# A change to a kernel

A Trainium2 kernel in raw Bass. Each change is traced through the code before it is run; then its result is given, and at the end why.

## The inputs

From the reference program:

~~~python
D_MODEL = 2048
BATCH = 1
SEQ = 512
DEPTH = 1
DEC_BATCH = 8
DEC_SEQ = 4
PAST_LEN = 2048
PAGE_SIZE = 128
N_HEADS = 8
HEAD_DIM = 128
ATTN_WIDTH = N_HEADS * HEAD_DIM
N_KV_HEADS = 2
GROUP = N_HEADS // N_KV_HEADS
KV_WIDTH = N_KV_HEADS * HEAD_DIM
IDX_HEADS = 16
IDX_DIM = 64
TOPK_MAX = 256
QBLOCK = 128
ROPE_THETA = 10000.0
CONV_WIDTH = D_MODEL - ATTN_WIDTH
CONV_KERNEL = 31
D_FF = -(-8 * D_MODEL // (3 * 256)) * 256
EPS = 1e-6
SPLIT_SIZES = (ATTN_WIDTH, KV_WIDTH, KV_WIDTH, IDX_HEADS * IDX_DIM, IDX_DIM, IDX_HEADS, 2 * CONV_WIDTH)
IN_WIDTH = sum(SPLIT_SIZES)
kernel_name = 'dsa_conformer_hybrid_step'
_gather_rows = jax.vmap(lambda rows, idx: rows[idx])
_drawn_inputs = setup_inputs
def setup_inputs(seed: int = 0) -> dict:
    key = jax.random.key(seed)
    ks = jax.random.split(key, 20)
    f32 = jnp.float32
    n_pages = PAST_LEN // PAGE_SIZE
    n_pool = (DEC_BATCH * n_pages * 5) // 4
    def nrm(k, shape, s):
        return jax.random.normal(k, shape, f32) * s
    page_table = jax.random.permutation(ks[6], n_pool)[:DEC_BATCH * n_pages].reshape(DEC_BATCH, n_pages).astype(jnp.int32)
    return {
        'x_prompt': nrm(ks[0], (BATCH, SEQ, D_MODEL), 1.0),
        'x_sample': nrm(ks[1], (DEC_BATCH, DEC_SEQ, D_MODEL), 1.0),
        'cache_k': nrm(ks[2], (DEPTH, n_pool, PAGE_SIZE, N_KV_HEADS, HEAD_DIM), 1.0),
        'cache_v': nrm(ks[3], (DEPTH, n_pool, PAGE_SIZE, N_KV_HEADS, HEAD_DIM), 1.0),
        'cache_idx_k': nrm(ks[4], (DEPTH, n_pool, PAGE_SIZE, IDX_DIM), 1.0),
        'state_conv': nrm(ks[5], (DEPTH, DEC_BATCH, CONV_KERNEL - 1, CONV_WIDTH), 0.5),
        'page_table': page_table,
        'norm_attn': 1.0 + nrm(ks[7], (DEPTH, D_MODEL), 0.05),
        'w_in': nrm(ks[8], (DEPTH, D_MODEL, IN_WIDTH), D_MODEL ** -0.5),
        'conv_dw': nrm(ks[9], (DEPTH, CONV_KERNEL, CONV_WIDTH), CONV_KERNEL ** -0.5),
        'conv_dw_bias': nrm(ks[10], (DEPTH, CONV_WIDTH), 0.02),
        'conv_ln_g': 1.0 + nrm(ks[11], (DEPTH, CONV_WIDTH), 0.05),
        'conv_ln_b': nrm(ks[12], (DEPTH, CONV_WIDTH), 0.02),
        'w_out': nrm(ks[13], (DEPTH, D_MODEL, D_MODEL), D_MODEL ** -0.5),
        'norm_ffn': 1.0 + nrm(ks[14], (DEPTH, D_MODEL), 0.05),
        'w_gate': nrm(ks[15], (DEPTH, D_MODEL, D_FF), D_MODEL ** -0.5),
        'w_up': nrm(ks[16], (DEPTH, D_MODEL, D_FF), D_MODEL ** -0.5),
        'w_down': nrm(ks[17], (DEPTH, D_FF, D_MODEL), D_FF ** -0.5),
        'norm_final': 1.0 + nrm(ks[18], (D_MODEL,), 0.05),
    }
def setup_inputs(seed=0):
    import zlib
    import numpy as np
    out = dict(_drawn_inputs(seed))
    spreads = {}
    factors = {'conv_dw_bias': 3.185, 'conv_ln_b': 6.484}
    for name, (base, spread) in spreads.items():
        noise = np.random.default_rng([zlib.crc32(name.encode()), seed]).standard_normal(out[name].shape)
        drawn = base * np.exp(spread * noise) if base else spread * noise
        out[name] = __import__('jax').numpy.asarray(drawn.astype(out[name].dtype))
    for name, factor in factors.items():
        out[name] = (out[name] * factor).astype(out[name].dtype)
    return out
~~~

## The kernel

This version passes the check below. Parts that the changes do not touch are left out, as marked.

~~~python
from contextlib import ExitStack, contextmanager
import numpy as np
import concourse.bass as bass
from concourse import mybir
F32 = mybir.dt.float32
F32R = mybir.dt.float32r
BF16 = mybir.dt.bfloat16
I32 = mybir.dt.int32
ALU = mybir.AluOpType
ACT = mybir.ActivationFunctionType
AX = mybir.AxisListType
P = 128
D = 2048
SEQ = 512
B, T = 8, 4
NS = B * T
NT = SEQ + NS
HALF = NT // 2
KT = D // P
NH, NKV, HD = 8, 2, 128
GRP = NH // NKV
IH, ID = 16, 64
PAST, PAGE = 2048, 128
NPG = PAST // PAGE
CW_, CK = 1024, 31
CT = CW_ // P
DFF = 5632
EPS = 1e-6
KP_, KS_ = min(256, SEQ // 4), min(256, (PAST + T) // 4)
INVALID, TAKEN, MASKED = -3.0e38, -3.3e38, -1.0e30
ISCALE = float(ID) ** -0.5 * float(IH) ** -0.5
ASCALE = float(HD) ** -0.5
COL_Q, COL_K, COL_V, COL_QI, COL_KI = 0, 1024, 1280, 1536, 2560
COL_U = COL_KI + ID + IH
KIW = ID + IH
EARLY = 3
LATE = 8
NA = 10
ND = CK - NA
CN = ND + 1
RING = 4
IB = 4
SLOTS = 4
SPP = 2
UK = 8
CH, CJ = 4, 11
DK = (6, 5)
P_QI = 0
P_U = P_QI + 4
P_Q = P_U + 8
P_K = P_Q + 4
P_V = P_K + 1
P_OUT = P_V + 1
P_FFN = P_OUT + KT // 2
P_CH = CJ + KT // 2
P_ALL = P_FFN + CH * P_CH
M_U, M_OUT, M_ALL = 2 * P_U + 1, 2 * P_OUT + 1, 2 * P_ALL + 1
NCONST = 13
NSK = PAST + NS
SW = [P * (i + 1) for i in range(4)]
SO = [0, 0, 256, 640]
BO = [0, 128, 384, 768]
class Unit:
    def __init__(self, p, q):
        self.n = 4 * p + 2 + q
        self.slot = (2 + q) % RING
        self.fill = p + (2 + q) // RING + 1
        self.first = isinstance(p, int) and self.n < RING
class Chain:
    def __init__(self, eng, sem):
        self.eng, self.sem, self.n, self.reg = eng, sem, 0, 0
    def link(self, ins):
        ins.then_inc(self.sem, 1)
        self.n += 1
        self.eng.wait_ge(self.sem, self.n + self.reg)
    @contextmanager
    def loop(self, start, end, per):
        n0 = self.n
        with self.eng.Fori(start, end) as i:
            self.reg = per * (i - start)
            yield i
        assert self.n == n0 + per
        self.n, self.reg = n0 + per * (end - start), 0
def build(nc, a, o):
    with ExitStack() as ctx:
        def sem(name):
            return ctx.enter_context(nc.semaphore(name))
        base = -(-nc.sbuf_base // 32) * 32
        ctx.enter_context(nc.sbuf_tensor("fence", [P, 53194], F32))
        def at(name, shape, dt, offset):
            return nc.alloc_sbuf_tensor_at(name, shape, dt, offset=base + offset)
# ... lines 92 to 97 left out
        ident = at("ident", [P, P], F32, C0)
# ... lines 99 to 103 left out
        S0 = C0 + 2816
        qT = at("qT", [P, 8, NT], F32, S0)
        kT = at("kT", [P, NKV, NT], F32, S0 + 17408)
        vN = at("vN", [P, 5, 256], F32, S0 + 21760)
# ... lines 108 to 117 left out
        R0 = S0 + 62656
# ... lines 119 to 138 left out
        gbuf = at("gbuf", [P, SEQ + CK - 1 + B * (CK - 1 + T)], F32, R0)
# ... lines 140 to 145 left out
        cout = at("cout", [CK - 1 + NS, CW_], F32, S0 + 26880)
        tapS = at("tapS", [P, B, T, CK], F32, S0 + 17408)
        y2 = at("y2", [P, SEQ], F32, S0 + 21760)
        tap = at("tap", [P, 2, SEQ], F32, S0 + 49728)
        vT = at("vT", [P, NKV, NT], F32, S0 + 49728)
        kN = at("kN", [P, 5, 256], F32, S0 + 38848)
        mu = at("mu", [P, NT], F32, S0 + 21760)
        rl = at("rl", [P, NT], F32, S0 + 23936)
        sq = at("sq", [P, 2, NT], F32, S0 + 49728)
        pP = at("pP", [P, 3, SEQ], F32, S0 + 36672)
        pPT = at("pPT", [P, 2, 4, P], F32, S0 + 42816)
        pages = at("pages", [P, SLOTS, 4, 256], F32, R0)
        kpT = at("kpT", [P, 2, NKV, 512], F32, R0 + 16384)
        pS = at("pS", [P, NSK], F32, S0 + 36672)
        pST = at("pST", [P, 17, P], F32, S0 + 44992)
        h = at("h", [P, KT, NT], F32, S0)
        hidh = at("hidh", [P, CJ, NT], F32R, S0 + 34816)
        hidl = at("hidl", [P, CJ, NT], F32R, S0 + 58752)
        gt = at("gt", [P, NT], F32, S0 + 82688)
# ... lines 165 to 173 left out
        page = at("page", [P, B * NPG], I32, S0 + 35904)[64:65, :]
        m8 = at("m8", [P, 4, 8], F32, S0 + 36416)
        ps = ctx.enter_context(nc.psum_tensor("ps", [P, 8, 512], F32))
        s_raw = [sem(f"s_raw{i}") for i in range(RING)]
        s_hi, s_lo = sem("s_hi"), sem("s_lo")
        s_mm = sem("s_mm")
        s_ev = sem("s_ev")
        s_proj = sem("s_proj")
        s_const, s_cst = sem("s_const"), sem("s_cst")
        s_ct, s_cc = sem("s_ct"), sem("s_cc")
        s_xn = [sem("s_xn0"), sem("s_xn1")]
        s_xt, s_xe, s_xg, s_xh, s_xl = sem("s_xt"), sem("s_xe"), sem("s_xg"), sem("s_xh"), sem("s_xl")
        s_ssq = sem("s_ssq")
        s_sp = [sem("s_sp0"), sem("s_sp1")]
        s_rs, s_rd, s_rb, s_tab = sem("s_rs"), sem("s_rd"), sem("s_rb"), sem("s_tab")
        s_dve, s_pool = sem("s_dve"), sem("s_pool")
        s_wt, s_wtc = sem("s_wt"), sem("s_wtc")
        s_is, s_ir, s_ia = sem("s_is"), sem("s_ir"), sem("s_ia")
# ... lines 192 to 198 left out
        s_sg, s_conv, s_tg, s_tt, s_co = sem("s_sg"), sem("s_conv"), sem("s_tg"), sem("s_tt"), sem("s_co")
# ... lines 200 to 205 left out
                                                           ("l1", "yc", "sqd", "sqm", "l2", "sd", "yn", "yh"))
        s_mu, s_rl, s_ysl = sem("s_mu"), sem("s_rl"), sem("s_ysl")
        s_mix = sem("s_mix")
        s_qp = sem("s_qp")
        s_s, s_nm, s_p, s_pn, s_pt, s_pc, s_o, s_oh, s_ol = (sem("s_" + x) for x in
                                                             ("s", "nm", "p", "pn", "pt", "pc", "o", "oh", "ol"))
        s_pg = [sem(f"s_pg{i}") for i in range(SLOTS)]
        s_pgp = [sem(f"s_pgp{i}") for i in range(SLOTS)]
        s_chunk = sem("s_chunk")
        s_kca, s_kcd, s_ks = sem("s_kca"), sem("s_kcd"), sem("s_ks")
        s_gb, s_gm, s_gp, s_gn, s_gt, s_gc, s_gh, s_gl = (sem("s_g" + x) for x in "bmpntchl")
        s_xr = [sem("s_xr0"), sem("s_xr1")]
        s_h, s_sqh, s_sqs = sem("s_h"), sem("s_sqh"), sem("s_sqs")
        s_r2, s_r2s, s_r2d = sem("s_r2"), sem("s_r2s"), sem("s_r2d")
        s_n2h, s_n2 = sem("s_n2h"), sem("s_n2")
        s_silu, s_hm, s_hh, s_hid = sem("s_silu"), sem("s_hm"), sem("s_hh"), sem("s_hid")
        s_gf, s_yt, s_ys, s_yd = (sem("s_" + x) for x in ("gf", "yt", "ys", "yd"))
# ... lines 223 to 234 left out
        kc = a["cache_k"][0].rearrange("n s k d -> n s (k d)")
        vc = a["cache_v"][0].rearrange("n s k d -> n s (k d)")
        ic = a["cache_idx_k"][0]
        NPOOL = ic.shape[0]
        block = ctx.enter_context(nc.Block())
        def halves(ap):
            return ap.rearrange("p (h n) -> p h n", h=2)
        def tile_of(buf, j):
            return buf[:, bass.ds(j, 1), :].rearrange("p a (h n) -> p (a h) n", h=2)
        def acc(slot, p0=0, p1=P):
            return ps[p0:p1, 2 * slot:2 * slot + 2, 0:HALF]
        flat = ps[:, :, :].rearrange("p b n -> p (b n)")
        score_row = flat[:, 0:NSK]
        gs = gbuf[:, SEQ + CK - 1:].rearrange("p (b s) -> p b s", b=B)
        def row_banks(i):
            return flat[0:tok[i], D * (i % 2):D * (i % 2) + D]
        def pv_bank(kv):
            return ps[:, (7, 4)[kv], 0:4 * GRP * T].rearrange("p (b g t) -> p g b t", b=4, g=GRP)
        def mixed(x, kv, g):
            c0 = SEQ + 4 * T * g
            return x[:, GRP * kv:GRP * kv + GRP, c0:c0 + 4 * T].rearrange("p g (b t) -> p g b t", b=4)
        def rows_out(eng, dst, src, last, width, sem_done):
            eng.copy(dst[:, 0:4, :], src.rearrange("p (i d) -> p i d", i=4))
            eng.copy(dst[0:NS, 4, :], last).then_inc(sem_done, 1)
        def store_rows(eng, prompt, sample, src, sem_done):
            eng.dma_start(prompt.rearrange("(i p) d -> p i d", p=P), src[:, 0:4, :]).then_inc(sem_done, 16)
            eng.dma_start(sample, src[0:NS, 4, :]).then_inc(sem_done, 16)
        def index_pages(eng, b, g0, g1, landed):
            if b >= IB:
                eng.wait_ge(s_it, 2 * (b - IB + 1))
            with eng.Fori(g0, g1) as g:
                pg = eng.value_load(page[0:1, bass.ds(b * NPG + g, 1)], min_val=0, max_val=NPOOL - 1)
                eng.dma_start(idxN[:, b % IB, bass.ds(g, 1), :].rearrange("p a d -> p (a d)"),
                              ic[bass.ds(pg, 1), :, :].rearrange("a s d -> (a s) d")).then_inc(landed[b % IB], 16)
        def page_chunks(eng, k0, k1, landed):
            def chunks(src, n, p0, first):
                for s in range(SLOTS):
                    if not first:
                        eng.wait_ge(s_chunk, n + s - SLOTS + 1)
                    for k in range(k0, k1):
                        pg = eng.value_load(page[0:1, bass.ds(p0 + 4 * s + k, 1)], min_val=0, max_val=NPOOL - 1)
                        eng.dma_start(pages[:, s, k, :], src[bass.ds(pg, 1), :, :].rearrange("a s d -> (a s) d")
                                      ).then_inc(landed[s], 16)
            eng.wait_ge(s_page, 16)
            eng.wait_ge(s_mix, CT)
            for g in range(2):
                for v, src in enumerate((kc, vc)):
                    first = g == 0 and v == 0
                    if first:
                        chunks(src, 0, 0, True)
                    with eng.Fori(1 if first else 0, 16 // SLOTS) as r:
                        chunks(src, 32 * g + 16 * v + SLOTS * r, 64 * g + 4 * SLOTS * r, False)
        @block.sync
        def _(sp):
            def load(u, src, k=UK, cols=P):
                if not u.first:
                    sp.wait_ge(s_lo, u.n - RING + 1)
                sp.dma_start(raw[:, u.slot, 0:k, 0:cols], src).then_inc(s_raw[u.slot], 16)
            def col(w, c, hf):
                return w[:, UK * hf:UK * hf + UK, bass.ds(c, P)]
# ... lines 295 to 309 left out
            def conv_input(i):
                for q in range(4):
                    load(Unit(P_U + i, q), col(w_in, COL_U + P * i + CW_ * (q // 2), q % 2))
# ... lines 313 to 320 left out
                    load(Unit(P_Q + i, q), col(w_in, COL_Q + 256 * i + P * (q // 2), q % 2))
            for q in range(8):
                load(Unit(P_K, q), col(w_in, COL_K + P * (q // 2), q % 2))
            def residual(i, s):
                sp.dma_start(xTr[:, s, :], xT_dram[:, bass.ds(2 * i + s, 1), :].rearrange("p a n -> p (a n)")
                             ).then_inc(s_xr[s], 16)
            for q in range(4):
                load(Unit(P_OUT, q), col(w_out, P * (q // 2), q % 2))
            page_chunks(sp, 0, SPP, s_pg)
            sp.wait_ge(s_sp[0], 48)
            sp.wait_ge(s_sp[1], 32)
            sp.wait_ge(s_gl, 4)
            for s in range(2):
                residual(0, s)
            with sp.Fori(1, 8) as i:
                for q in range(4):
                    load(Unit(P_OUT + i, q), col(w_out, 256 * i + P * (q // 2), q % 2))
                    if q % 2:
                        sp.wait_ge(s_ev, M_OUT + 2 * i + q // 2 - 1)
                        residual(i, q // 2)
            with sp.Fori(0, CH) as c:
# ... lines 342 to 345 left out
                with sp.Fori(0, 8) as i:
                    for q in range(4):
                        hf = q % 2
                        load(Unit(p0 + CJ + i, q),
                             w_down[:, bass.ds(CJ * c + DK[0] * hf, DK[hf]), bass.ds(256 * i + P * (q // 2), P)],
                             k=DK[hf])
            sp.wait_ge(s_mm, 2 * M_ALL)
            sp.dma_start(gfb[:, :], a["norm_final"].partition_broadcast(P)).then_inc(s_gf, 16)
            for i in range(5):
# ... lines 355 to 364 left out
        def _(pool):
# ... lines 366 to 404 left out
            def low(u):
                pool.wait_ge(s_hi, u.n + 1)
                nc.gpsimd.tensor_tensor(wlo[:, u.slot, :, :], raw[:, u.slot, :, :], whi[:, u.slot, :, :].bitcast(F32),
                                        ALU.subtract).then_inc(s_lo, 1)
            def tap_sums(c, a0, a1):
                for k in range(max(a0, 1), a1):
                    n = (NA - 1) * c + k
                    pool.wait_ge(s_tap, NA * c + k + 1)
                    if k >= 2:
                        pool.wait_ge(s_add, n - 1)
                    nc.gpsimd.tensor_tensor(y2[:, :], y2[:, :], tap[:, (k - 1) % 2, :], ALU.add).then_inc(s_add, 1)
            def sampled_products(c):
                pool.wait_ge(s_tg, c + 1)
                if not (isinstance(c, int) and c == 0):
                    pool.wait_ge(s_ssum, 2 * c)
                for t in range(T):
                    nc.gpsimd.tensor_tensor(tapS[:, :, t, :], gs[:, :, t:t + CK], cw[:, bass.ds(c, 1), :].to_broadcast(
                        [P, B, CK]), ALU.mult).then_inc(s_smul, 1)
# ... lines 423 to 425 left out
            def conv_step(i):
                for q in range(4):
                    if q == 0:
                        sampled_products(i - 1)
                    tap_sums(i - 1, NA * q // 4, NA * (q + 1) // 4)
                    low(Unit(P_U + i, 4 + q))
# ... lines 432 to 438 left out
            def lows(p):
                for q in range(4):
                    low(Unit(p, 4 + q))
# ... lines 442 to 446 left out
            pool.wait_ge(s_rl, 1)
            for c in range(CT):
                nc.gpsimd.tensor_tensor(y[:, c, :], y[:, c, :], rl[:, :], ALU.mult).then_inc(s_yn, 1)
            with pool.Fori(P_Q + 3, P_OUT) as p:
                lows(p)
            pool.wait_ge(s_nc, 2)
            store_rows(pool, o["k_prompt"][0, 0].rearrange("s k d -> s (k d)"),
# ... lines 454 to 459 left out
        def _(act):
            def hi(u, cols=P):
                act.wait_ge(s_raw[u.slot], 16 * u.fill)
                if not u.first:
                    act.wait_ge(s_mm, u.n - RING + 1)
                nc.scalar.copy(whi[:, u.slot, :, 0:cols], raw[:, u.slot, :, 0:cols]).then_inc(s_hi, 1)
            def x_high(n):
                i, kb = divmod(n, 4)
                act.wait_ge(s_xg, n + 1)
                nc.scalar.copy(xhi[:, 4 * kb:4 * kb + 4, P * i:P * i + tok[i]], xg[:, n % 2, :, 0:tok[i]]
                               ).then_inc(s_xh, 1)
            act.wait_ge(s_ct, 1)
            nc.scalar.copy(vec[:, :], ps[:, 0, 0:56]).then_inc(s_cc, 1)
            nc.scalar.copy(cw[:, :, :], ps[:, 1, 0:CT * CK].rearrange("p (c k) -> p c k", c=CT)).then_inc(s_cc, 1)
            for i in range(5):
# ... lines 475 to 497 left out
            def hi4(p):
                for q in range(4):
                    hi(Unit(p, 4 + q))
# ... lines 501 to 532 left out
            def sigmoid_gate(m):
                act.wait_ge(s_ev, m + 1)
                nc.scalar.activation(sg[:, :], sg[:, :], ACT.Sigmoid).then_inc(s_sg, 1)
            def state_rows(c):
                act.wait_ge(s_tt, c + 1)
                nc.scalar.copy(cout[:, bass.ds(c * P, P)], ps[0:CK - 1 + NS, 6, 0:P]).then_inc(s_co, 1)
            def tap_products(c, a0, a1):
                for k in range(a0, a1):
                    if k >= 3:
                        act.wait_ge(s_add, (NA - 1) * c + k - 2)
                    if k == 0:
                        dst = y2[:, :]
                    else:
                        dst = tap[:, (k - 1) % 2, :]
                    nc.scalar.activation(dst, gbuf[:, ND + k:ND + k + SEQ], ACT.Copy,
                                         scale=cw[:, bass.ds(c, 1), ND + k]).then_inc(s_tap, 1)
            def conv_highs(i):
                act.wait_ge(s_tg, i)
                if not (isinstance(i, int) and i == 1):
                    act.wait_ge(s_conv, CN * (i - 1))
                for q in range(4):
                    tap_products(i - 1, NA * q // 4, NA * (q + 1) // 4)
                    hi(Unit(P_U + i, 4 + q))
            def conv_step(i):
                conv_highs(i)
                sigmoid_gate(M_U + 2 * i + 1)
                state_rows(i - 1)
# ... lines 560 to 579 left out
                nc.scalar.activation(y[:, c, :], y[:, c, :], ACT.Silu, bias=vec[:, 48 + c:49 + c],
                                     scale=vec[:, 40 + c:41 + c]).then_inc(s_ysl, 1)
            hi4(P_K)
            hi(Unit(P_V, 4))
            hi(Unit(P_V, 5))
            act.wait_ge(s_nt, 2)
            rows_out(nc.scalar, kN, flat[:, 2048:3072], ps[0:NS, 6, 0:256], 256, s_nc)
            hi(Unit(P_V, 6))
            hi(Unit(P_V, 7))
            act.wait_ge(s_ysl, CT)
            act.wait_ge(s_mm, 2 * M_OUT)
            for c in range(CT):
                nc.scalar.copy(xhi[:, 8 + c, :], y[:, c, :]).then_inc(s_yh, 1)
                if c == 1:
                    act.wait_ge(s_nt, 3)
# ... lines 595 to 619 left out
            for g in range(2):
                for q in range(16 * g, 16 * g + 16):
                    act.wait_ge(s_chunk, 16 * g + q + 1)
                    if q >= 2:
                        act.wait_ge(s_ks, q - 1)
                    nc.scalar.copy(kpT[:, q % 2, 0, :], ps[:, 5, :]).then_inc(s_kca, 1)
                act.wait_ge(s_gm, g + 1)
                if g == 0:
# ... lines 628 to 632 left out
                for c in range(5):
# ... lines 634 to 638 left out
                            "p (k n) -> p k n", k=4)).then_inc(s_gc, 1)
                    else:
                        nc.scalar.copy(pST[0:NS, 16, :], ps[0:NS, 5, 0:P]).then_inc(s_gc, 1)
                act.wait_ge(s_chunk, 32 * g + 32)
                for kv in range(NKV):
                    nc.scalar.copy(mixed(xhi, kv, g), pv_bank(kv)).then_inc(s_gh, 1)
            def square(j):
                act.wait_ge(s_h, j + 1)
                act.wait_ge(s_sqs, j + 1)
                nc.scalar.activation(halves(sq2[:, :]), tile_of(h, j), ACT.Square).then_inc(s_sqh, 1)
            with act.Fori(0, 8) as i:
                for s in range(2):
                    hi(Unit(P_OUT + i, 4 + 2 * s))
                    hi(Unit(P_OUT + i, 5 + 2 * s))
                    square(2 * i + s)
            act.wait_ge(s_r2, 1)
            nc.scalar.activation(halves(rstd2[:, :]), ps[:, 4:6, 0:HALF], ACT.Sqrt, bias=stat[:, 0:1], scale=1.0 / D
                                 ).then_inc(s_r2s, 1)
            for k in range(KT):
                nc.scalar.copy(xhi[:, k, :], hg[:, k, :]).then_inc(s_n2h, 1)
            def ffn_act(c, last):
                p0 = P_FFN + P_CH * c
                with act.Fori(0, CJ) as j:
                    hi(Unit(p0 + j, 4))
                    hi(Unit(p0 + j, 5))
                    act.wait_ge(s_ev, 2 * p0 + 2 * j + 2)
                    nc.scalar.activation(gt[:, :], gt[:, :], ACT.Silu).then_inc(s_silu, 1)
                    hi(Unit(p0 + j, 6))
# ... lines 667 to 684 left out
        def _(dve):
            ve = nc.vector
            ch = Chain(dve, s_dve)
            def lo(u, cols=P):
                dve.wait_ge(s_hi, u.n + 1)
                ve.tensor_tensor(wlo[:, u.slot, :, 0:cols], raw[:, u.slot, :, 0:cols],
                                 whi[:, u.slot, :, 0:cols].bitcast(F32), ALU.subtract).then_inc(s_lo, 1)
            def x_low(n):
                i, kb = divmod(n, 4)
                dve.wait_ge(s_xh, n + 1)
                dst = (slice(None), slice(4 * kb, 4 * kb + 4), slice(P * i, P * i + tok[i]))
                ve.tensor_tensor(xlo[dst], xg[:, n % 2, :, 0:tok[i]], xhi[dst].bitcast(F32), ALU.subtract
                                 ).then_inc(s_xl, 1)
# ... lines 698 to 739 left out
            def rope(dst, slot, m, before, cos, sin, width):
                dve.wait_ge(s_proj, before)
                ve.tensor_tensor(dst, acc(slot), cos, ALU.mult)
                r = width // 2
                for p0 in range(0, P, r):
                    q0 = p0 + r if p0 // r % 2 == 0 else p0 - r
                    ins = ve.tensor_tensor(rt2[p0:p0 + r], acc(slot, q0, q0 + r), sin[p0:p0 + r], ALU.mult)
                ins.then_inc(s_ev, 1)
                dve.wait_ge(s_ev, m + 1)
                ve.tensor_tensor(dst, dst, rt2, ALU.add).then_inc(s_proj, 1)
            def pair(p, first, second, mid=None, lows=True):
                if lows:
                    lo(Unit(p, 4))
                    lo(Unit(p, 5))
                dve.wait_ge(s_mm, 4 * p + 4)
                first()
                if mid:
                    mid()
                if lows:
                    lo(Unit(p, 6))
                    lo(Unit(p, 7))
                dve.wait_ge(s_mm, 4 * p + 6)
                second()
            def rope_pair(p, dst, j, before, cos, sin, width, **more):
                pair(p, lambda: rope(tile_of(dst, j), 0, 2 * p + 1, before, cos, sin, width),
                     lambda: rope(tile_of(dst, j + 1), 1, 2 * p + 2, before + 1, cos, sin, width), **more)
# ... lines 766 to 800 left out
            def topk_waits(count):
                dve.wait_ge(s_topk, count)
                ve.tensor_copy(stat[:, 61:62], stat[:, 60:61])
# ... lines 804 to 821 left out
            ch.link(ve.tensor_tensor(scS[:, PAST:NSK], ps[0:NS, 4, 0:NS], tailm[:, :], ALU.add))
            ve.memset(gbuf[:, 0:CK - 1], 0.0).then_inc(s_xs, 1)
            def taps(c, k0, k1):
                yp = y[:, bass.ds(c, 1), 0:SEQ].rearrange("p a n -> p (a n)")
                for k in range(k0, k1):
                    wk = cw[:, bass.ds(c, 1), k]
                    if k == 0:
                        ve.tensor_scalar(yp, gbuf[:, 0:SEQ], wk, vec[:, bass.ds(32 + c, 1)], ALU.mult, ALU.add
                                         ).then_inc(s_conv, 1)
                    else:
                        dve.wait_ge(s_conv, CN * c + k)
                        ve.scalar_tensor_tensor(yp, gbuf[:, k:k + SEQ], wk, yp, ALU.mult, ALU.add).then_inc(s_conv, 1)
            def convolved(c):
                taps(c, ND // 2, ND)
                ys = y[:, bass.ds(c, 1), SEQ:NT].rearrange("p a n -> p (a n)")
                dve.wait_ge(s_smul, T * c + T)
                ve.reduce_sum(ys, tapS[:, :, :, :].rearrange("p b t k -> p (b t) k"), AX.X).then_inc(s_ssum, 1)
                dve.wait_ge(s_ssum, 2 * c + 1)
                ve.tensor_scalar(ys, ys, vec[:, bass.ds(32 + c, 1)], None, ALU.add).then_inc(s_ssum, 1)
                yp = y[:, bass.ds(c, 1), 0:SEQ].rearrange("p a n -> p (a n)")
                dve.wait_ge(s_conv, CN * c + ND)
                dve.wait_ge(s_add, (NA - 1) * c + NA - 1)
                ve.tensor_tensor(yp, yp, y2[:, :], ALU.add).then_inc(s_conv, 1)
            def gated(c):
                if not (isinstance(c, int) and c == 0):
                    dve.wait_ge(s_conv, CN * c)
                ve.tensor_copy(gs[:, :, 0:CK - 1], stT[:, bass.ds(c, 1), :].rearrange("p a (b s) -> p (a b) s", b=B))
                dve.wait_ge(s_sg, c + 1)
                ve.tensor_tensor(gbuf[:, CK - 1:CK - 1 + SEQ], ga[:, 0:SEQ], sg[:, 0:SEQ], ALU.mult)
                ch.link(ve.tensor_tensor(gs[:, :, CK - 1:], ga[:, SEQ:].rearrange("p (b t) -> p b t", b=B),
                                         sg[:, SEQ:].rearrange("p (b t) -> p b t", b=B), ALU.mult))
                if not (isinstance(c, int) and c == 0):
                    dve.wait_ge(s_tt, c)
                ve.tensor_copy(tg[:, 0:CK - 1], gbuf[:, SEQ:SEQ + CK - 1])
                ve.tensor_copy(tg[:, CK - 1:CK - 1 + NS].rearrange("p (b t) -> p b t", b=B), gs[:, :, CK - 1:]).then_inc(s_tg, 1)
            def plain(dst, slot):
                ve.tensor_tensor(dst, acc(slot), rs2, ALU.mult).then_inc(s_ev, 1)
            def topk_sample(rounds, base):
                with dve.Fori(0, rounds) as r:
                    topk_round(base + 2 * r)
            def topk_round(base):
                half_round(base, 0)
                half_round(base, 1)
            def half_round(base, n):
                if n % 2 == 0:
                    ve.max(m8[0:NS, 0, :], scS[:, :]).then_inc(s_topk, 1)
                else:
                    ve.match_replace(scS[:, :], m8[0:NS, 0, :], scS[:, :], TAKEN).then_inc(s_topk, 1)
                topk_waits(base + n + 1)
            def u_step(c, conv):
                pair(P_U + c, lambda: plain(halves(ga[:, :]), 0), lambda: plain(halves(sg[:, :]), 1),
                     mid=(lambda: taps(c - 1, 0, ND // 2)) if conv else None, lows=False)
                if conv:
                    convolved(c - 1)
                gated(c)
                topk_round(T0 + 2 * c)
# ... lines 878 to 950 left out
            for g in range(2):
                for q in range(16 * g, 16 * g + 16):
                    dve.wait_ge(s_chunk, 16 * g + q + 1)
                    if q >= 2:
                        dve.wait_ge(s_ks, q - 1)
                    ve.tensor_copy(kpT[:, q % 2, 1, :], ps[:, 6, :]).then_inc(s_kcd, 1)
                dve.wait_ge(s_gb, g + 1)
                ch.link(ve.reduce_max(stat[:, 34:35], score_row, AX.X))
                ve.tensor_scalar(stat[:, 32:33], stat[:, 34:35], -ASCALE, None, ALU.mult).then_inc(s_gm, 1)
                dve.wait_ge(s_gp, g + 1)
                ch.link(ve.reciprocal(stat[:, 33:34], stat[:, 33:34]))
                ve.tensor_scalar(pS[:, :], pS[:, :], stat[:, 33:34], None, ALU.mult).then_inc(s_gn, 1)
                for kv in range(NKV):
                    dve.wait_ge(s_gh, 2 * g + kv + 1)
                    ve.tensor_tensor(mixed(xlo, kv, g), pv_bank(kv), mixed(xhi, kv, g).bitcast(F32),
                                     ALU.subtract).then_inc(s_gl, 1)
            ve.memset(sqa[:, :], 0.0).then_inc(s_sqs, 1)
            dve.wait_ge(s_sqs, 1)
            def residual(j, s, count):
                dve.wait_ge(s_xr[s], count)
                ve.tensor_tensor(tile_of(h, j), acc(s), halves(xTr[:, s, :]), ALU.add).then_inc(s_ev, 1)
                dve.wait_ge(s_ev, M_OUT + j + 1)
                ve.tensor_scalar(tile_of(hg, j), tile_of(h, j), vec[:, bass.ds(16 + j, 1)], None, ALU.mult
                                 ).then_inc(s_h, 1)
                dve.wait_ge(s_sqh, j + 1)
                ve.tensor_tensor(sqa[:, :], sqa[:, :], sq2[:, :], ALU.add).then_inc(s_sqs, 1)
                dve.wait_ge(s_sqs, j + 2)
            dve.wait_ge(s_lo, 4 * P_OUT + 6)
            with dve.Fori(0, 8) as i:
                pair(P_OUT + i, lambda: residual(2 * i, 0, 16 * i + 16), lambda: residual(2 * i + 1, 1, 16 * i + 16))
            for k in range(KT):
                dve.wait_ge(s_n2h, k + 1)
                ve.tensor_tensor(xlo[:, k, :], hg[:, k, :], xhi[:, k, :].bitcast(F32), ALU.subtract).then_inc(s_n2, 1)
            dve.wait_ge(s_r2s, 1)
            ch.link(ve.reciprocal(rstd2[:, :], rstd2[:, :]))
            r22 = halves(rstd2[:, :])
            def ffn_dve(c, last):
                p0 = P_FFN + P_CH * c
                def up(j):
                    ve.tensor_tensor(halves(ut[:, :]), acc(1), r22, ALU.mult).then_inc(s_ev, 1)
                    dve.wait_ge(s_ev, 2 * (p0 + j) + 3)
                    dve.wait_ge(s_silu, CJ * c + j + 1)
                    ve.tensor_tensor(ut[:, :], ut[:, :], gt[:, :], ALU.mult).then_inc(s_hm, 1)
                    dve.wait_ge(s_hh, CJ * c + j + 1)
                    ve.tensor_tensor(tile_of(hidl, j), halves(ut[:, :]), tile_of(hidh, j).bitcast(F32), ALU.subtract
                                     ).then_inc(s_hid, 1)
                    dve.wait_ge(s_hid, CJ * c + j + 1)
# ... lines 998 to 1001 left out
                def add(j, s):
                    ve.tensor_tensor(tile_of(h, j), acc(s), tile_of(h, j), ALU.add).then_inc(s_ev, 1)
# ... lines 1004 to 1021 left out
        def _(pe):
            te = nc.tensor
            def unit(u, slot, hf, k=UK, k0=0, cols=P, xh=xhi, xl=xlo):
                pe.wait_ge(s_lo, u.n + 1)
                for t in range(k):
                    for w, x in ((whi, xh), (whi, xl), (wlo, xh)):
                        for half in range(2):
                            ins = te.matmul(ps[0:cols, 2 * slot + half, 0:HALF], w[:, u.slot, t, 0:cols],
                                            x[:, k0 + t, HALF * half:HALF * half + HALF],
                                            start=(hf == 0 and t == 0 and w is whi and x is xh),
                                            stop=(hf == 1 and t == k - 1 and w is wlo))
                ins.then_inc(s_mm, 1)
            def tile(p, s):
                if not (isinstance(p, int) and p == 0 and s == 0):
                    pe.wait_ge(s_ev, 2 * p + s)
                for hf in range(2):
                    unit(Unit(p, 2 * s + hf), s, hf, k0=UK * hf)
            def pair(p):
                tile(p, 0)
                tile(p, 1)
# ... lines 1042 to 1092 left out
            def head_sum(n):
                b, c = divmod(n, 3)
                pe.wait_ge(s_dr, n + 1)
                if c < 2:
                    te.matmul(ps[0:2 * NS, c, :], wsel[:, b, :, :].rearrange("p r n -> p (r n)"), rel[:, n % 2, :],
                              start=(b == 0), stop=(b == B - 1)).then_inc(s_hs, 1)
                else:
                    te.matmul(ps[0:NS, 4, 0:NS], wsel[0:64, b, 0, :], rel[0:64, n % 2, 0:NS],
                              start=(b == 0), stop=(b == B - 1)).then_inc(s_hs, 1)
# ... lines 1102 to 1138 left out
            def new_state(c):
                pe.wait_ge(s_tg, c + 1)
                if not (isinstance(c, int) and c == 0):
                    pe.wait_ge(s_co, c)
                te.transpose(ps[:, 6, 0:P], tg[:, :], ident[:, :]).then_inc(s_tt, 1)
# ... lines 1144 to 1169 left out
            def in_rows(src):
                for i in range(5):
                    for kv in range(NKV):
                        r = tok[i]
                        ins = te.transpose(ps[0:r, 4 + i // 2, 256 * (i % 2) + P * kv:256 * (i % 2) + P * kv + P],
                                           src[:, kv, P * i:P * i + r], ident[:, :])
                ins.then_inc(s_nt, 1)
# ... lines 1177 to 1219 left out
            def keys(q):
                n = 32 * (q // 16) + q % 16
                pe.wait_ge(s_pg[n % SLOTS], 16 * SPP * (n // SLOTS + 1))
                pe.wait_ge(s_pgp[n % SLOTS], 16 * (4 - SPP) * (n // SLOTS + 1))
                if q >= 1:
                    pe.wait_ge(s_kca, q)
                    pe.wait_ge(s_kcd, q)
                for kv in range(NKV):
                    for k in range(4):
                        ins = te.transpose(ps[:, 5 + kv, P * k:P * k + P], pages[:, n % SLOTS, k, P * kv:P * kv + P],
                                           ident[:, :])
                ins.then_inc(s_chunk, 1)
            for g in range(2):
                if g == 1:
# ... lines 1234 to 1270 left out
                for j in range(16):
                    n = 32 * g + 16 + j
                    r0 = 32 * (j // 4)
                    pe.wait_ge(s_pg[n % SLOTS], 16 * SPP * (n // SLOTS + 1))
                    pe.wait_ge(s_pgp[n % SLOTS], 16 * (4 - SPP) * (n // SLOTS + 1))
                    for k in range(4):
                        for kv in range(NKV):
                            ins = te.matmul(ps[:, (7, 4)[kv], 16 * (j // 4):16 * (j // 4) + 16],
                                            pages[:, n % SLOTS, k, P * kv:P * kv + P],
                                            pST[:, 4 * (j % 4) + k, r0 + 16 * kv:r0 + 16 * kv + 16],
                                            start=(j % 4 == 0 and k == 0), stop=False, skip_group_check=True)
                    if j % 4 == 3:
                        for kv in range(NKV):
                            ins = te.matmul(ps[:, (7, 4)[kv], 16 * (j // 4):16 * (j // 4) + 16],
                                            vN[0:NS, 4, P * kv:P * kv + P],
                                            pST[0:NS, 16, r0 + 16 * kv:r0 + 16 * kv + 16],
                                            start=False, stop=True, skip_group_check=True)
                    ins.then_inc(s_chunk, 1)
            pe.wait_ge(s_gl, 4)
            pe.wait_ge(s_mix, CT)
            with pe.Fori(0, 8) as i:
                pair(P_OUT + i)
            pe.wait_ge(s_sqs, KT + 1)
            for half in range(2):
                ins = te.matmul(ps[:, 4 + half, 0:HALF], ones[:, :], sqa[:, HALF * half:HALF * half + HALF],
                                start=True, stop=True)
            ins.then_inc(s_r2, 1)
            pe.wait_ge(s_n2, KT)
            def ffn_pe(c):
                p0 = P_FFN + P_CH * c
                with pe.Fori(0, CJ) as j:
                    pair(p0 + j)
                with pe.Fori(0, 8) as i:
                    for s in range(2):
                        pe.wait_ge(s_ev, 2 * (p0 + CJ + i) + s)
                        for hf in range(2):
                            pe.wait_ge(s_hid, CJ * c + (DK[0] if hf == 0 else CJ))
                            unit(Unit(p0 + CJ + i, 2 * s + hf), s, hf, k=DK[hf], k0=DK[0] * hf, xh=hidh, xl=hidl)
            with pe.Fori(0, CH) as c:
# ... lines 1310 to 1319 left out
_INS = ['x_prompt', 'x_sample', 'cache_k', 'cache_v', 'cache_idx_k', 'state_conv', 'page_table', 'norm_attn', 'w_in',
        'conv_dw', 'conv_dw_bias', 'conv_ln_g', 'conv_ln_b', 'w_out', 'norm_ffn', 'w_gate', 'w_up', 'w_down',
        'norm_final']
_OUTS = [('y_prompt', (1, SEQ, D)), ('y_sample', (B, T, D)), ('k_prompt', (1, 1, SEQ, NKV, HD)),
# ... lines 1324 to 1326 left out
def constants():
    f32 = np.float32
    pos = np.concatenate([np.arange(SEQ), np.tile(PAST + np.arange(T), B)]).astype(f32)
# ... lines 1330 to 1350 left out
def kernel(**inputs):
# ... lines 1352 to 1355 left out
    for name, v in [(n, np.ascontiguousarray(inputs[n])) for n in _INS] + list(constants().items()):
        arrays[f"in_{name}"] = v
        a[name] = nc.dram_tensor(f"in_{name}", v.shape, mybir.dt.from_np(v.dtype), kind="ExternalInput").ap()
    for name, shape in _OUTS:
        o[name] = nc.dram_tensor(f"out_{name}", shape, F32, kind="ExternalOutput").ap()
    a['xT_dram'] = nc.dram_tensor("xT_dram", (D, NT), F32, kind="Internal").ap()
# ... lines 1362 to 1365 left out
~~~

## The check

Each version is built for the chip and then run in the instruction-level simulator with its race detector on. The run must end, and the outputs must be finite and agree with the reference within bounds. A version can fail by a data race, a semaphore race, a deadlock, NaN or inf, wrong values, a read of memory that it has not written, or a refusal by the build. The simulator fills memory that was never written with NaN and refuses most reads of bytes that still belong to an earlier tile.

## Change 1, to the kernel above

~~~diff
--- before.py
+++ after.py
@@ -37,10 +37,10 @@
 LATE = 8
 NA = 10
 ND = CK - NA
-CN = ND + 1
+CN = ND + 2
 RING = 4
 IB = 4
-SLOTS = 4
+SLOTS, RSLOTS = 16, 12
 SPP = 2
 UK = 8
 CH, CJ = 4, 11
@@ -146,6 +146,7 @@
         cout = at("cout", [CK - 1 + NS, CW_], F32, S0 + 26880)
         tapS = at("tapS", [P, B, T, CK], F32, S0 + 17408)
         y2 = at("y2", [P, SEQ], F32, S0 + 21760)
+        y3 = at("y3", [P, SEQ], F32, S0 + 23936)
         tap = at("tap", [P, 2, SEQ], F32, S0 + 49728)
         vT = at("vT", [P, NKV, NT], F32, S0 + 49728)
         kN = at("kN", [P, 5, 256], F32, S0 + 38848)
@@ -154,10 +155,12 @@
         sq = at("sq", [P, 2, NT], F32, S0 + 49728)
         pP = at("pP", [P, 3, SEQ], F32, S0 + 36672)
         pPT = at("pPT", [P, 2, 4, P], F32, S0 + 42816)
-        pages = at("pages", [P, SLOTS, 4, 256], F32, R0)
+        ring_pages = at("ring_pages", [P, RSLOTS, 4, 256], F32, 0)
+        own_pages = at("own_pages", [P, SLOTS - RSLOTS, 4, 256], F32, R0)
         kpT = at("kpT", [P, 2, NKV, 512], F32, R0 + 16384)
         pS = at("pS", [P, NSK], F32, S0 + 36672)
         pST = at("pST", [P, 17, P], F32, S0 + 44992)
+        oS = at("oS", [P, 256], F32, S0 + 36672)
         h = at("h", [P, KT, NT], F32, S0)
         hidh = at("hidh", [P, CJ, NT], F32R, S0 + 34816)
         hidl = at("hidl", [P, CJ, NT], F32R, S0 + 58752)
@@ -179,13 +182,13 @@
         s_mm = sem("s_mm")
         s_ev = sem("s_ev")
         s_proj = sem("s_proj")
-        s_const, s_cst = sem("s_const"), sem("s_cst")
+        s_const = sem("s_const")
         s_ct, s_cc = sem("s_ct"), sem("s_cc")
         s_xn = [sem("s_xn0"), sem("s_xn1")]
         s_xt, s_xe, s_xg, s_xh, s_xl = sem("s_xt"), sem("s_xe"), sem("s_xg"), sem("s_xh"), sem("s_xl")
         s_ssq = sem("s_ssq")
         s_sp = [sem("s_sp0"), sem("s_sp1")]
-        s_rs, s_rd, s_rb, s_tab = sem("s_rs"), sem("s_rd"), sem("s_rb"), sem("s_tab")
+        s_rs, s_rd, s_rb = sem("s_rs"), sem("s_rd"), sem("s_rb")
         s_dve, s_pool = sem("s_dve"), sem("s_pool")
         s_wt, s_wtc = sem("s_wt"), sem("s_wtc")
         s_is, s_ir, s_ia = sem("s_is"), sem("s_ir"), sem("s_ia")
@@ -206,6 +209,7 @@
                                                            ("l1", "yc", "sqd", "sqm", "l2", "sd", "yn", "yh"))
         s_mu, s_rl, s_ysl = sem("s_mu"), sem("s_rl"), sem("s_ysl")
         s_mix = sem("s_mix")
+        s_os, s_ot = sem("s_os"), sem("s_ot")
         s_qp = sem("s_qp")
         s_s, s_nm, s_p, s_pn, s_pt, s_pc, s_o, s_oh, s_ol = (sem("s_" + x) for x in
                                                              ("s", "nm", "p", "pn", "pt", "pc", "o", "oh", "ol"))
@@ -216,7 +220,7 @@
         s_gb, s_gm, s_gp, s_gn, s_gt, s_gc, s_gh, s_gl = (sem("s_g" + x) for x in "bmpntchl")
         s_xr = [sem("s_xr0"), sem("s_xr1")]
         s_h, s_sqh, s_sqs = sem("s_h"), sem("s_sqh"), sem("s_sqs")
-        s_r2, s_r2s, s_r2d = sem("s_r2"), sem("s_r2s"), sem("s_r2d")
+        s_r2, s_r2s = sem("s_r2"), sem("s_r2s")
         s_n2h, s_n2 = sem("s_n2h"), sem("s_n2")
         s_silu, s_hm, s_hh, s_hid = sem("s_silu"), sem("s_hm"), sem("s_hh"), sem("s_hid")
         s_gf, s_yt, s_ys, s_yd = (sem("s_" + x) for x in ("gf", "yt", "ys", "yd"))
@@ -249,7 +253,8 @@
         def row_banks(i):
             return flat[0:tok[i], D * (i % 2):D * (i % 2) + D]
         def pv_bank(kv):
-            return ps[:, (7, 4)[kv], 0:4 * GRP * T].rearrange("p (b g t) -> p g b t", b=4, g=GRP)
+            rows = ps[:, (4, 7)[kv], 0:P].rearrange("p (b v g t) -> p b v g t", b=4, v=NKV, g=GRP)
+            return rows[:, :, kv, :, :].rearrange("p b g t -> p g b t")
         def mixed(x, kv, g):
             c0 = SEQ + 4 * T * g
             return x[:, GRP * kv:GRP * kv + GRP, c0:c0 + 4 * T].rearrange("p g (b t) -> p g b t", b=4)
@@ -266,24 +271,24 @@
                 pg = eng.value_load(page[0:1, bass.ds(b * NPG + g, 1)], min_val=0, max_val=NPOOL - 1)
                 eng.dma_start(idxN[:, b % IB, bass.ds(g, 1), :].rearrange("p a d -> p (a d)"),
                               ic[bass.ds(pg, 1), :, :].rearrange("a s d -> (a s) d")).then_inc(landed[b % IB], 16)
+        def page_slot(n):
+            s = n % SLOTS
+            return ring_pages[:, s, :, :] if s < RSLOTS else own_pages[:, s - RSLOTS, :, :]
         def page_chunks(eng, k0, k1, landed):
-            def chunks(src, n, p0, first):
-                for s in range(SLOTS):
-                    if not first:
-                        eng.wait_ge(s_chunk, n + s - SLOTS + 1)
-                    for k in range(k0, k1):
-                        pg = eng.value_load(page[0:1, bass.ds(p0 + 4 * s + k, 1)], min_val=0, max_val=NPOOL - 1)
-                        eng.dma_start(pages[:, s, k, :], src[bass.ds(pg, 1), :, :].rearrange("a s d -> (a s) d")
-                                      ).then_inc(landed[s], 16)
             eng.wait_ge(s_page, 16)
-            eng.wait_ge(s_mix, CT)
-            for g in range(2):
-                for v, src in enumerate((kc, vc)):
-                    first = g == 0 and v == 0
-                    if first:
-                        chunks(src, 0, 0, True)
-                    with eng.Fori(1 if first else 0, 16 // SLOTS) as r:
-                        chunks(src, 32 * g + 16 * v + SLOTS * r, 64 * g + 4 * SLOTS * r, False)
+            eng.wait_ge(s_mm, 2 * M_OUT)
+            for n in range(64):
+                g, v, s = n // 32, n // 16 % 2, n % SLOTS
+                if n == RSLOTS:
+                    eng.wait_ge(s_mix, CT)
+                if n >= SLOTS:
+                    eng.wait_ge(s_chunk, n - SLOTS + 1)
+                for k in range(k0, k1):
+                    at0 = 64 * g + 4 * (n % 16) + k
+                    pg = eng.value_load(page[0:1, at0:at0 + 1], min_val=0, max_val=NPOOL - 1)
+                    eng.dma_start(page_slot(n)[:, k, :],
+                                  (kc, vc)[v][bass.ds(pg, 1), :, :].rearrange("a s d -> (a s) d")
+                                  ).then_inc(landed[s], 16)
         @block.sync
         def _(sp):
             def load(u, src, k=UK, cols=P):
@@ -321,12 +326,13 @@
                     load(Unit(P_Q + i, q), col(w_in, COL_Q + 256 * i + P * (q // 2), q % 2))
             for q in range(8):
                 load(Unit(P_K, q), col(w_in, COL_K + P * (q // 2), q % 2))
+            page_chunks(sp, 0, SPP, s_pg)
             def residual(i, s):
                 sp.dma_start(xTr[:, s, :], xT_dram[:, bass.ds(2 * i + s, 1), :].rearrange("p a n -> p (a n)")
                              ).then_inc(s_xr[s], 16)
+            sp.wait_ge(s_chunk, 64 - SLOTS + RSLOTS)
             for q in range(4):
                 load(Unit(P_OUT, q), col(w_out, P * (q // 2), q % 2))
-            page_chunks(sp, 0, SPP, s_pg)
             sp.wait_ge(s_sp[0], 48)
             sp.wait_ge(s_sp[1], 32)
             sp.wait_ge(s_gl, 4)
@@ -447,7 +453,7 @@
             pool.wait_ge(s_rl, 1)
             for c in range(CT):
                 nc.gpsimd.tensor_tensor(y[:, c, :], y[:, c, :], rl[:, :], ALU.mult).then_inc(s_yn, 1)
-            with pool.Fori(P_Q + 3, P_OUT) as p:
+            with pool.Fori(P_Q + 3, P_V) as p:
                 lows(p)
             pool.wait_ge(s_nc, 2)
             store_rows(pool, o["k_prompt"][0, 0].rearrange("s k d -> s (k d)"),
@@ -580,12 +586,8 @@
                 nc.scalar.activation(y[:, c, :], y[:, c, :], ACT.Silu, bias=vec[:, 48 + c:49 + c],
                                      scale=vec[:, 40 + c:41 + c]).then_inc(s_ysl, 1)
             hi4(P_K)
-            hi(Unit(P_V, 4))
-            hi(Unit(P_V, 5))
             act.wait_ge(s_nt, 2)
             rows_out(nc.scalar, kN, flat[:, 2048:3072], ps[0:NS, 6, 0:256], 256, s_nc)
-            hi(Unit(P_V, 6))
-            hi(Unit(P_V, 7))
             act.wait_ge(s_ysl, CT)
             act.wait_ge(s_mm, 2 * M_OUT)
             for c in range(CT):
@@ -639,7 +641,11 @@
                             "p (k n) -> p k n", k=4)).then_inc(s_gc, 1)
                     else:
                         nc.scalar.copy(pST[0:NS, 16, :], ps[0:NS, 5, 0:P]).then_inc(s_gc, 1)
+                if g == 1:
+                    hi4(P_V)
                 act.wait_ge(s_chunk, 32 * g + 32)
+                nc.scalar.copy(oS[:, :], ps[:, 7, 0:256]).then_inc(s_os, 1)
+                act.wait_ge(s_ot, g + 1)
                 for kv in range(NKV):
                     nc.scalar.copy(mixed(xhi, kv, g), pv_bank(kv)).then_inc(s_gh, 1)
             def square(j):
@@ -828,9 +834,13 @@
                     if k == 0:
                         ve.tensor_scalar(yp, gbuf[:, 0:SEQ], wk, vec[:, bass.ds(32 + c, 1)], ALU.mult, ALU.add
                                          ).then_inc(s_conv, 1)
+                    elif k == 1:
+                        ve.tensor_scalar(y3[:, :], gbuf[:, 1:1 + SEQ], wk, None, ALU.mult).then_inc(s_conv, 1)
                     else:
-                        dve.wait_ge(s_conv, CN * c + k)
-                        ve.scalar_tensor_tensor(yp, gbuf[:, k:k + SEQ], wk, yp, ALU.mult, ALU.add).then_inc(s_conv, 1)
+                        dst = y3[:, :] if k % 2 else yp
+                        dve.wait_ge(s_conv, CN * c + k - 1)
+                        ve.scalar_tensor_tensor(dst, gbuf[:, k:k + SEQ], wk, dst, ALU.mult, ALU.add
+                                                ).then_inc(s_conv, 1)
             def convolved(c):
                 taps(c, ND // 2, ND)
                 ys = y[:, bass.ds(c, 1), SEQ:NT].rearrange("p a n -> p (a n)")
@@ -840,6 +850,8 @@
                 ve.tensor_scalar(ys, ys, vec[:, bass.ds(32 + c, 1)], None, ALU.add).then_inc(s_ssum, 1)
                 yp = y[:, bass.ds(c, 1), 0:SEQ].rearrange("p a n -> p (a n)")
                 dve.wait_ge(s_conv, CN * c + ND)
+                ve.tensor_tensor(yp, yp, y3[:, :], ALU.add).then_inc(s_conv, 1)
+                dve.wait_ge(s_conv, CN * c + ND + 1)
                 dve.wait_ge(s_add, (NA - 1) * c + NA - 1)
                 ve.tensor_tensor(yp, yp, y2[:, :], ALU.add).then_inc(s_conv, 1)
             def gated(c):
@@ -960,6 +972,10 @@
                 dve.wait_ge(s_gp, g + 1)
                 ch.link(ve.reciprocal(stat[:, 33:34], stat[:, 33:34]))
                 ve.tensor_scalar(pS[:, :], pS[:, :], stat[:, 33:34], None, ALU.mult).then_inc(s_gn, 1)
+                if g == 1:
+                    dve.wait_ge(s_lo, 4 * P_V + 6)
+                    for q in range(4):
+                        lo(Unit(P_V, 4 + q))
                 for kv in range(NKV):
                     dve.wait_ge(s_gh, 2 * g + kv + 1)
                     ve.tensor_tensor(mixed(xlo, kv, g), pv_bank(kv), mixed(xhi, kv, g).bitcast(F32),
@@ -975,7 +991,6 @@
                 dve.wait_ge(s_sqh, j + 1)
                 ve.tensor_tensor(sqa[:, :], sqa[:, :], sq2[:, :], ALU.add).then_inc(s_sqs, 1)
                 dve.wait_ge(s_sqs, j + 2)
-            dve.wait_ge(s_lo, 4 * P_OUT + 6)
             with dve.Fori(0, 8) as i:
                 pair(P_OUT + i, lambda: residual(2 * i, 0, 16 * i + 16), lambda: residual(2 * i + 1, 1, 16 * i + 16))
             for k in range(KT):
@@ -1226,7 +1241,7 @@
                     pe.wait_ge(s_kcd, q)
                 for kv in range(NKV):
                     for k in range(4):
-                        ins = te.transpose(ps[:, 5 + kv, P * k:P * k + P], pages[:, n % SLOTS, k, P * kv:P * kv + P],
+                        ins = te.transpose(ps[:, 5 + kv, P * k:P * k + P], page_slot(n)[:, k, P * kv:P * kv + P],
                                            ident[:, :])
                 ins.then_inc(s_chunk, 1)
             for g in range(2):
@@ -1274,18 +1289,17 @@
                     pe.wait_ge(s_pg[n % SLOTS], 16 * SPP * (n // SLOTS + 1))
                     pe.wait_ge(s_pgp[n % SLOTS], 16 * (4 - SPP) * (n // SLOTS + 1))
                     for k in range(4):
-                        for kv in range(NKV):
-                            ins = te.matmul(ps[:, (7, 4)[kv], 16 * (j // 4):16 * (j // 4) + 16],
-                                            pages[:, n % SLOTS, k, P * kv:P * kv + P],
-                                            pST[:, 4 * (j % 4) + k, r0 + 16 * kv:r0 + 16 * kv + 16],
-                                            start=(j % 4 == 0 and k == 0), stop=False, skip_group_check=True)
+                        ins = te.matmul(ps[r0:r0 + 32, 7, 0:256], pST[:, 4 * (j % 4) + k, r0:r0 + 32],
+                                        page_slot(n)[:, k, :], start=(j % 4 == 0 and k == 0), stop=False,
+                                        skip_group_check=True)
                     if j % 4 == 3:
-                        for kv in range(NKV):
-                            ins = te.matmul(ps[:, (7, 4)[kv], 16 * (j // 4):16 * (j // 4) + 16],
-                                            vN[0:NS, 4, P * kv:P * kv + P],
-                                            pST[0:NS, 16, r0 + 16 * kv:r0 + 16 * kv + 16],
-                                            start=False, stop=True, skip_group_check=True)
+                        ins = te.matmul(ps[r0:r0 + 32, 7, 0:256], pST[0:NS, 16, r0:r0 + 32], vN[0:NS, 4, :],
+                                        start=False, stop=True, skip_group_check=True)
                     ins.then_inc(s_chunk, 1)
+                pe.wait_ge(s_os, g + 1)
+                for kv in range(NKV):
+                    ins = te.transpose(ps[:, (4, 7)[kv], 0:P], oS[:, P * kv:P * kv + P], ident[:, :])
+                ins.then_inc(s_ot, 1)
             pe.wait_ge(s_gl, 4)
             pe.wait_ge(s_mix, CT)
             with pe.Fori(0, 8) as i:
~~~

### Trace

1. Hunks in order.
- `CN` 22→23; `SLOTS` 4→16, `RSLOTS` = 12.
- New `y3` at S0+23936.
- `pages` becomes `ring_pages` (offset 0, 49152 B) and `own_pages` (R0, 16384 B); new `oS` at S0+36672.
- `s_cst`, `s_tab`, `s_r2d` removed; `s_os`, `s_ot` added.
- `pv_bank` reads banks (4, 7), columns 0:128.
- `page_chunks` is unrolled over 64 chunks, with new waits.
- SP: pages move before the `P_OUT` loads, and those wait on `s_chunk` 60.
- Pool: `lows` ends at `P_V`.
- ACT: the `P_V` highs move into g == 1; `oS` copy added.
- DVE: odd taps go into `y3`; `lo(Unit(P_V, 4+q))` added; the wait on `s_lo` 86 dropped.
- PE: the PV matmul swaps operands into bank 7; transposes of `oS` added.

2. Constants: ND=21, P_U=4, P_Q=12, P_K=16, P_V=17, P_OUT=18, M_OUT=37. `Unit(P_V,4..7)` has n=74..77, slots 2,3,0,1, the same units as `Unit(P_OUT,0..3)`. The three removed semaphores appear in no printed line. `s_pg` and `s_pgp` grow by 24.

3. Taps, c=0. k=0 writes `yp` (s_conv 1), k=1 writes `y3` (2). k=2 waits `s_conv` ≥ 1, which covers k=0; k=3 waits ≥ 2, which covers k=1; k=20 waits ≥ 19, which covers k=18. The `y3` add waits 21 and the `y2` add waits 22, so a tile gives 23 = CN. Can k=1 of tile c+1 overwrite `y3` early? `gated(c+1)` waits `CN*(c+1)` before those taps run, so no. Does ACT overwrite `y2` early? `conv_highs` waits `CN*(i-1)`, the scaled count.

4. `y3` spans S0+23936..25984 and overlaps `rl` and part of `vN` (21760..26880). `y2` ends at 23808. `rl` and `vN` come after the convolution; their writers are left out. An earlier tenant of those bytes would be declared in lines 119 to 138, also left out.

5. `ring_pages` sits at offset 0. `RSLOTS` × 4096 B = 49152 B equals three arrays of 4×8×128×4 B, the size of `raw`, `whi` and `wlo`; their offsets are left out. Do pages overwrite live weights? Both issuers wait `s_mm` ≥ 74, so units 0..73 have been multiplied. Each unit waited `s_lo`, which followed `s_hi`, which followed `s_raw`. All ring users are finished.

6. Return of the ring. Ring slots last hold chunks 48..59, and SP waits `s_chunk` ≥ 60 before loading units 74..77. `hi` waits `s_raw[slot]` ≥ 16·fill (fill 19, 19, 20, 20), so `whi` writes follow those loads; `lo` waits `s_hi`, so `wlo` writes follow too. The load of unit 77 waits `s_lo` ≥ 74, given by Pool's last trip p=16 (units 70..73). The order holds.

7. Deadlock? ACT reaches `hi4(P_V)` after its five `pST` copies of g=1. PE needs only those copies and the pages for chunks 48..59. SP issues chunk 63 after `s_chunk` ≥ 48, then waits 60. DVE increments `s_gn` before its new waits. `dve.wait_ge(s_lo, 74)` hands the semaphore over from Pool, and DVE is then the sole incrementer through 78, which makes the dropped wait redundant. PE waits `s_os`, which ACT gives after `hi4`, and `hi4` needs no later PE work. On SP, the waits `s_mm` 74 and `s_mix` follow the loads of units 66..73. No cycle appears; Pool's call of `page_chunks` is left out.

8. Page semaphores. Slot s receives chunks s, s+16, s+32, s+48, each adding 32 to `s_pg[s]`. For n=37, PE waits `s_pg[5]` ≥ 96. The next increments need `s_chunk` ≥ 38, which comes after that wait, so only the intended DMAs meet it. The index for n=37 is `at0` = 64+20+k, as before. Slots 12..15 at R0 wait `s_mix` at n=12 and end at R0+16384, where `kpT` starts.

9. Registers: `value_load` is now traced 128 times per engine, against 40 before, without enclosing loops. The Trainium skill does not say how many registers a sequencer has, so a refusal here cannot be derived from the printed lines.

10. PV matmul. Stationary `pST[:, 4*(j%4)+k, r0:r0+32]` is 128×32, moving is 128×256, and the output is `ps[r0:r0+32, 7, 0:256]` for r0 = 0, 32, 64, 96. The Trainium skill, "TensorE: Matmul & The Clock Gate", requires the column tile to match the output's start partition at 0/32/64/96, which holds. It also notes a quadrant-3 limitation in its bus table, a small build risk for r0=96. The Trainium skill, "PSUM — Partial Sum Buffer", says a first matmul clears bits only in the quadrants it writes, so the four groups are independent. The tail matmul (K=32, rows 0..31) follows full-row matmuls and accumulates where the bits are set.

11. Layout. `oS[row, 128·kv+d]` has row = (b, v, g, t) = 4·2·4·4 = 128. The transpose for kv gives [d, row], and `pv_bank` picks v == kv, the columns `r0+16*kv` used before. All 128×256 elements are written before the copy, which waits `s_chunk` ≥ 32g+32. The fp32 transposes are legal.

12. `oS` overlaps `pS` columns 0..255. Its earlier readers are PE's transposes into `pST`, which ACT waited for before its `pST` copies; DVE's scaling of `pS` precedes those transposes through `s_gn`. The g=1 `Exp` into `pS` follows `act.wait_ge(s_ot, 1)`, so the `oS` transposes are complete. The overlap is ordered in both directions.

13. Banks 4 and 7 after PV. The transpose into bank 7 waits `s_os`, so ACT's read is complete. ACT then reads bank 4, then bank 7; DVE reads bank 4 after `s_gh` 2g+1 while ACT reads bank 7, and bank 7 after 2g+2. The engines stay on different banks. Bank 4 also holds `score_row` columns 2048..2079, whose readers finished before `s_gn`. For g=1, the PE writes to bank 4 (scores) must follow `s_gl` ≥ 1 and those to bank 7 (PV) must follow `s_gl` ≥ 2; the lines under `if g == 1:` are left out. Both banks held PV results before the change, but the kv order is swapped: bank 7 is now released at `s_gl` 2. The g=1 PV needs `s_gn` 2, which DVE issues later, after `ch.link` waits on later instructions, so bank 7 is covered. Bank 4 is released at `s_gl` 1, earlier than before.

14. `s_os` and `s_ot` each have one incrementing engine, two increments, and waits at 1 and 2. `pair(P_OUT)` follows `s_gl` 4.

15. Weighing. No printed line yields a certain fault. The remaining risks, in order met, are a build refusal (registers, output at partition 96) and an unseen tenant under `y3`. The riskiest new access is the page DMA into the weight ring, closed by `eng.wait_ge(s_mm, 2 * M_OUT)` and, on return, by `sp.wait_ge(s_chunk, 64 - SLOTS + RSLOTS)`. The version is expected to pass.

Verdict before the run: it passes the check (chance of passing: 60 in 100).

### Result

The version passed the check.

## Why change 1 passed

A near version failed with a data race:

~~~text
PsumBankConflict: PSUM bank conflict (core 0): DVE READ(ps) and the earlier Activation READ(ps) both use PSUM bank 4, partitions 0-31, and nothing orders them: the earlier instruction is Activation instruction #442 and engine DVE is only synchronized with Activation instructions through #441.
Prior Instruction I-5919 : ACT TensorCopy out=[dt.float32r@xhi_52_set+2688:[[8704, 128], [544, 4], [1, 16]]] in=[dt.float32@ps_set+2192:[[4096, 128], [4, 4], [32, 4], [1, 4]]]  update:S[s_gh]++1
[cut]
~~~

From that version to this one:

~~~diff
--- before.py
+++ after.py
@@ -254,5 +254,5 @@
             return flat[0:tok[i], D * (i % 2):D * (i % 2) + D]
         def pv_bank(kv):
-            rows = ps[:, 4, P * kv:P * kv + P].rearrange("p (b v g t) -> p b v g t", b=4, v=NKV, g=GRP)
+            rows = ps[:, (4, 7)[kv], 0:P].rearrange("p (b v g t) -> p b v g t", b=4, v=NKV, g=GRP)
             return rows[:, :, kv, :, :].rearrange("p b g t -> p g b t")
         def mixed(x, kv, g):
@@ -1299,5 +1299,5 @@
                 pe.wait_ge(s_os, g + 1)
                 for kv in range(NKV):
-                    ins = te.transpose(ps[:, 4, P * kv:P * kv + P], oS[:, P * kv:P * kv + P], ident[:, :])
+                    ins = te.transpose(ps[:, (4, 7)[kv], 0:P], oS[:, P * kv:P * kv + P], ident[:, :])
                 ins.then_inc(s_ot, 1)
             pe.wait_ge(s_gl, 4)
~~~

The most fragile place is the read-out of the transposed PV result by two engines. ACT copies `pv_bank(kv)` for kv = 0 and then kv = 1, each with `then_inc(s_gh, 1)`. DVE reads `pv_bank(kv)` after `dve.wait_ge(s_gh, 2 * g + kv + 1)`, so its kv = 0 read is ordered only after ACT's kv = 0 copy and may overlap ACT's kv = 1 copy.

The deciding rule comes from the Trainium skill, "PSUM — Partial Sum Buffer": two engines on one bank and quadrant collide, read against read included, even on disjoint columns. The message agrees.

The near version put both halves in `ps[:, 4, P * kv:P * kv + P]`. Its prior instruction I-5919 reads at `ps_set+2192` = 2048 + 128 + 16: bank 4, the kv = 1 half, v = 1. DVE was synchronized only through #441, the kv = 0 copy, so the conflicting read is likely DVE's kv = 0 subtract; the message is cut there.

`ps[:, (4, 7)[kv], 0:P]`, in `pv_bank` and in the `oS` transposes, puts the overlapping pair on banks 4 and 7. The original kernel was protected the same way, by `(7, 4)[kv]`. The transpose into bank 7 overwrites PV output only after `pe.wait_ge(s_os, g + 1)`. The chip was not run.

The trace in hindsight. Step 13 decided it: DVE reads bank 4 while ACT reads bank 7. Step 15 ranked the weight ring above this as the riskiest access.

Step 1 is false in "the wait on `s_lo` 86 dropped": the dropped line is `dve.wait_ge(s_lo, 4 * P_OUT + 6)`, and with P_OUT = 18 that is 78, the value that step 7 uses. Step 9's counts hold for `page_chunks` alone: the earlier code traced five `chunks` bodies of 4 × 2 loads, 40 in all, four of the bodies inside `Fori`, and the new code traces 64 × 2 = 128.

The pass settles, for build and simulator only, the register count, the output at partition 96 and the tenant under `y3`. Steps 4, 5, 7, 12 and 13 rested partly on left-out lines: ring offsets, Pool's `page_chunks` call, the `Exp` into `pS`, the `if g == 1:` waits.

To carry over. When a change moves PSUM results that ACT and DVE read in a staggered pipeline, list for each DVE wait which ACT read can still be in flight, and check that the two lie in different banks or quadrants; disjoint columns of one bank do not separate two readers.
